# A change to a kernel

A Trainium2 kernel in raw Bass. Each change is traced through the code before it is run; then its result is given, and at the end why.

## The inputs

From the reference program:

~~~python
D_MODEL = 1024
BATCH = 1
SEQ = 512
DEPTH = 1
HEAD_DIM = 64
DIFF_HEADS = 4
DIFF_V_DIM = 2 * HEAD_DIM
DSA_HEADS = 4
DSA_LATENT = 128
DSA_V_DIM = 64
IDX_HEADS = 8
IDX_DIM = 32
DSA_TOPK_MAX = 256
MOBA_HEADS = 4
MOBA_BLOCK = 256
MOBA_TOPK_MAX = 3
N_BUCKETS = 32
MAX_DISTANCE = 128
N_BIAS_HEADS = DIFF_HEADS + DSA_HEADS + MOBA_HEADS
D_FF = 4 * D_MODEL
Q_BLOCK = 128
MOBA_Q_CHUNK = 32
EPS = 1e-6
A_Q = DIFF_HEADS * 2 * HEAD_DIM
A_K = DIFF_HEADS * 2 * HEAD_DIM
A_V = DIFF_HEADS * DIFF_V_DIM
B_Q = DSA_HEADS * DSA_LATENT
B_KV = DSA_LATENT
B_IQ = IDX_HEADS * IDX_DIM
B_IK = IDX_DIM
B_IW = IDX_HEADS
C_QKV = MOBA_HEADS * HEAD_DIM
G_COLS = 3 * D_MODEL
SPLIT_SIZES = (A_Q, A_K, A_V, B_Q, B_KV, B_IQ, B_IK, B_IW, C_QKV, C_QKV, C_QKV, G_COLS)
IN_COLS = A_Q + A_K + A_V + B_Q + B_KV + B_IQ + B_IK + B_IW + 3 * C_QKV + G_COLS
DEPTH_2 = 2
DEEPNORM_ALPHA = (2 * DEPTH_2) ** 0.25
DEEPNORM_BETA = (8 * DEPTH_2) ** -0.25
LN_EPS = 1e-5
CONV_CH = D_MODEL
def setup_inputs(seed=0):
    out = dict(first_inputs(seed))
    for name, value in second_inputs(seed + 1).items():
        if name != "x":
            out[name + "_2"] = value
    return out
def setup_inputs(seed=0):
    import zlib
    import numpy as np
    out = dict(_drawn_inputs(seed))
    spreads = {}
    factors = {'norm_mix': 4.771,
     'gate_b': 8.0,
     'diff_subln': 7.499,
     'dsa_kv_norm': 8.0,
     'norm_mlp': 3.163,
     'even_conv_b_2': 8.0,
     'even_conv_ln_g_2': 8.0,
     'even_conv_ln_b_2': 8.0,
     'even_ssm_conv_b_2': 8.0,
     'even_d_skip_2': 8.0,
     'even_ssm_norm_g_2': 8.0,
     'odd_head_norm_g_2': 8.0}
    for name, (base, spread) in spreads.items():
        noise = np.random.default_rng([zlib.crc32(name.encode()), seed]).standard_normal(out[name].shape)
        drawn = base * np.exp(spread * noise) if base else spread * noise
        out[name] = __import__('jax').numpy.asarray(drawn.astype(out[name].dtype))
    for name, factor in factors.items():
        out[name] = (out[name] * factor).astype(out[name].dtype)
    return out
~~~

## The kernel

This version passes the check below. Parts that the changes do not touch are left out, as marked.

~~~python
import math
from contextlib import ExitStack
import numpy as np
import concourse.bass as bass
from concourse import mybir
F32 = mybir.dt.float32
F32R = mybir.dt.float32r
ALU = mybir.AluOpType
ACT = mybir.ActivationFunctionType
AX = mybir.AxisListType
P = 128
D = 1024
S = 512
KC = D // P
NT = S // P
NEG = -1.0e30
TAKEN = -3.0e38
HEADS = 4
DH = 64
# ... lines 20 to 36 left out
CONV_W = 31
SSM_CONV = 4
SSM_HEADS = 16
# ... lines 40 to 45 stand in the diff
GLA_RANK = 16
MEM = 256
WC = 128
# ... lines 49 to 53 left out
ARENA = 25744
HALF = S // 2
HALVES = (slice(0, HALF), slice(HALF, S))
# ... lines 57 to 62 left out
O_PACKS = 12800
# ... lines 64 to 66 left out
ADA_LATE = 40
# ... lines 68 to 74 left out
NEAR = 8
ADA_AFTER = {1: 0, 4: 1, 7: 2, 10: 3}
ADA_SECOND = ADA_LATE + len(ADA_AFTER)
# ... lines 78 to 83 stand in the diff
    half = BUCKETS // 2
    large = half + (np.log(nf / np.float32(half)) / np.float32(math.log(128 / half)) * np.float32(half)).astype(np.int32)
    return np.where(n < half, n, np.minimum(large, BUCKETS - 1))
def shape_constants():
# ... lines 88 to 98 stand in the diff
    bucket = t5_bucket(dist)
    for m in range(width):
        onehot[bucket[m], m] = 1.0
    onehot[BUCKETS] = np.where(dist < 0, NEG, 0.0)
    return np.ascontiguousarray(square), onehot
# ... lines 104 to 106 left out
class Progress:
    def __init__(self, sem, name, known):
        self.sem, self.name, self.known = sem, name, known
        self.count, self.marks = 0, {}
    def up(self, *mark, by=1):
        self.count += by
        if mark:
            self.marks[mark] = self.count
        return by
# ... lines 116 to 120 left out
    def wait_ge(self, progress, *mark):
        value = mark[0] if isinstance(mark[0], int) else progress.at(*mark)
        if value > self.seen.get(progress.name, 0):
            self.seen[progress.name] = value
            self.e.wait_ge(progress.sem, value)
class Ring:
    def __init__(self, name, bufs, rings, after=None):
        self.bufs, self.after, self.known = bufs, after, rings.known and rings.known[name]
        self.place, self.freed, self.n = {}, {}, 0
        self.holds, self.out, self.before = [None] * len(bufs), set(), {}
# ... lines 131 to 149 left out
        self.before[key] = progress.name, count
# ... lines 151 to 159 left out
    def take(self, *key):
        while self.n % len(self.bufs) in self.out:
            self.n += 1
        i = self.n % len(self.bufs)
        self.n += 1
        freed = self.until(i)
        self.holds[i], self.place[key] = key, i
        return self.bufs[i], freed
    def of(self, *key):
        return self.bufs[0 if self.known is None else self.known["place"][key]]
    def free(self, progress, *key):
        self.freed[key] = progress.name, progress.count
# ... lines 172 to 184 left out
        self.low, self.halved, self.k0 = "dve", apart, 0
# ... lines 186 to 192 left out
VALUE_COLS = 2 * P
def value_units(name, w, c0, cols, x, tokens=S):
    made = []
    for j in range(cols // VALUE_COLS):
        for part in range(2):
            rows, c = slice(part * D // 2, (part + 1) * D // 2), c0 + j * VALUE_COLS
# ... lines 199 to 211 left out
def plan(A):
    w_in, even, odd, e_out = A["w_in"][0], A["even_w_in_2"][0], A["odd_w_in_2"][0], A["even_w_out_2"][0]
    ada = [Unit("ada", m, [A["ada_w"][0][:, m * P:(m + 1) * P]], split=False) for m in range(48)]
    rest = iter(ada[16:ADA_LATE])
# ... lines 216 to 293 left out
    for st in STEPS:
# ... lines 295 to 374 left out
        u.low = "pool"
# ... lines 376 to 378 left out
def program(nc, A, out, schedule):
    ctx = ExitStack()
    with ctx:
        def sb(name, shape, dtype=F32):
            return ctx.enter_context(nc.sbuf_tensor(name, shape, dtype))
# ... lines 384 to 391 left out
        d_again, d_rest = signal("again"), signal("rest")
# ... lines 393 to 405 left out
        high_slots = [sb(f"wh{i}", [P, SLOT_PITCH], F32R) for i in range(HIGH_SLOTS)]
        def two_views(name, words):
            start = -(-nc.sbuf_base // 32) * 32
            sb(name, [P, words + 8])
# ... lines 410 to 413 left out
        def raw_views():
            start = nc.sbuf_base
            assert start % (4 * P) == XH_START % (4 * P)
            sb("raws", [P, RAW_SLOTS * SLOT_PITCH])
# ... lines 418 to 420 left out
        raw_slots = raw_views()
        arena, arena_r = two_views("arena", ARENA)
# ... lines 423 to 429 stand in the diff
        sq = sb("sq", [P, 2, S])
        eps_t = sb("eps", [P, 4])
        lamb = sb("lamb", [P, 3 * P])
        modc = sb("modc", [P, 7 * KC])
        soft = sb("soft", [P, 64])
        gates = sb("gates", [P, 2, S])
# ... lines 436 to 443 stand in the diff
            assert off + n <= ARENA, (off, shape)
            v = (arena_r if r else arena)[:, off:off + n]
# ... lines 446 to 467 left out
        att4 = Ring("att4", banks[4:8], rings)
        sq_rings = {}
        before = None
        EVEN_SQ = ("conv", "g0", "g1")
        for st in ("mix", "n0", "r0", "r1", "conv", "g0", "g1") + tuple((i, j) for i in (1, 2) for j in range(3)):
# ... lines 473 to 479 left out
        packs, _ = area(O_PACKS, 6, P)
# ... lines 481 to 500 left out
        def columns(name, m, k):
            n, at, _ = col[name]
# ... lines 503 to 527 left out
        bias, o = area(o, 12, S)
# ... lines 529 to 535 left out
        row_tiles = [(name, h, qt) for name in "cb" for h in range(HEADS) for qt in range(NT)]
# ... lines 537 to 541 left out
        pick = stat
# ... lines 543 to 615 left out
        conv = val[:, :, 0:S]
        O_Z = o
        zT, o = area(o, KC, S)
        O_XBC = o
        xbc, o = area(o, XBC_C, S)
        O_RAW = o
        raw, o = area(o, 3, XW_)
        XP, o = area(o, SSM_HEADS, P)
        XW, o = area(o, SSM_HEADS, DH)
        ST, o = area(o, SSM_HEADS, P)
        BM, o = area(o, 2, P)
        CB, o = area(o, 2, P)
        sets = [area(o, 3, 4, P)[0], area(O_RAW, 3, 4, P)[0]]
        o += 12 * P
        tmp4, o = area(o, 2, S)
        dts, o = area(o, 8, 64)
        DE, o = area(o, SSM_HEADS)
# ... lines 633 to 638 stand in the diff
        pair = lambda a: a.rearrange("p (g two) d -> p g two d", two=2)
        v4 = lambda a: a.rearrange("p (c h) -> p c h", c=NT)
        qT, o = area(0, KC, S)
# ... lines 642 to 664 left out
        low, o = area(o, S)
        wg2, o = area(o, 512)
        again, _ = area(ARENA - S, S)
        KE = bcs
        gT, o = area(o, KC, S)
        dec, o = area(o, 4, 8)
# ... lines 671 to 678 left out
        out_bias, _ = area(o, D)
# ... lines 680 to 741 left out
        def chunk_of(u, k):
            if isinstance(u.x, str):
# ... lines 744 to 751 left out
                return y_high[:, k, :], y_low[:, k, :]
# ... lines 753 to 756 left out
        def sync_program(e):
            w = Once(e)
            e.dma_start(xin, A["x"][0].rearrange("(t p) n -> p t n", p=P)).then_inc(d_x.sem, d_x.up("x", by=16))
            w.wait_ge(pool, "packs zero")
            for name, _ in pack_lists[0]:
                n, at, rows = col[name]
                e.dma_start(packs[at:at + rows, n, :], pack_rows(name)).then_inc(d_pack[n].sem, d_pack[n].up("all", by=16))
# ... lines 764 to 770 stand in the diff
                        e.dma_start(packs[at:at + rows, n, :], pack_rows(name)).then_inc(d_pack[n].sem, d_pack[n].up("all", by=16))
                e.dma_start(packs[:, 3, :], conv_rows[0:P, :]).then_inc(d_pack[3].sem, d_pack[3].up("all", by=16))
                e.dma_start(packs[0:CONV_W * KC - P, 4, :], conv_rows[P:CONV_W * KC, :]).then_inc(
                    d_pack[4].sem, d_pack[4].up("all", by=16))
            for u in units:
# ... lines 776 to 790 left out
                for d in u.dram:
                    dst = chunks(flat(u, 0), u.kc, u.cols)[:, :, c:c + d.shape[1]]
                    e.dma_start(dst, d.rearrange("(k p) n -> p k n", p=P)).then_inc(
                        d_raw[u.raw].sem, d_raw[u.raw].up("unit", u.n, by=16))
                    c += d.shape[1]
            for t, half in OUT_ORDER:
                w.wait_ge(dve, "out", t, half)
                e.dma_start(out[0, t * P:(t + 1) * P, half * 512:(half + 1) * 512], ot_part(t, half)).then_inc(d_out.sem, d_out.up("all", by=16))
            w.wait_ge(d_out, "all")
            w.wait_ge(d_strip, "strip")
        def tensor_program(e):
# ... lines 802 to 853 left out
            def lead_products(us, half, sums=None, sums_at=4):
                hs = HALVES[half]
                outs = [(lin.of(*u.out) if half else bank_of(u))[:, hs] for u in us]
                for k in range(KC):
                    for u, b in zip(us, outs):
                        hi, lo = chunks(high_flat(u), u.kc, u.cols), chunks(flat(u, 1), u.kc, u.cols)
                        xh, _ = chunk_of(u, k)
# ... lines 861 to 870 left out
                for k, u, b in lows:
                    hi = chunks(high_flat(u), u.kc, u.cols)
                    _, xl = chunk_of(u, k)
# ... lines 874 to 1048 left out
            def run_units(steps):
                steps = list(steps)
                while steps:
# ... lines 1052 to 1064 left out
                    else:
                        group = [u, steps.pop(0)] if u.pair else [u]
# ... lines 1067 to 1158 left out
            for i in range(17):
                if i < 16:
                    h, qt = tiles[i]
                    for m in range(2):
                        rows = slice(DH * m, DH * (m + 1))
# ... lines 1164 to 1198 left out
            def block_out(h):
                if h % 2 == 0:
                    _, freed = att_out.take("o", "c", h // 2)
# ... lines 1202 to 1217 left out
            def row_scores(name, h, qt):
                if name == "c":
                    rows = slice(DH * (h % 2), DH * (h % 2 + 1))
# ... lines 1221 to 1284 left out
            w.wait_ge(*freed)
            w.wait_ge(dve, "adt")
# ... lines 1287 to 1302 stand in the diff
                b, freed = att4.take("y", st)
                w.wait_ge(*freed)
                w.wait_ge(dve, "xp", c, q4 // 2)
                w.wait_ge(dve, "dec", st)
                w.wait_ge(pool, "ce", st)
                w.wait_ge(pool, "scan zero")
                if c:
                    w.wait_ge(dve, "state", c - 1, q4 // 2)
                for half in range(2):
                    heads = [q4 * 4 + half * 2 + par for par in range(2)]
                    o_ = b[:, half * P:(half + 1) * P]
                    e.matmul(o_, XP[:, heads[0], :], DEC[:, heads[0] % 4, :], start=True, stop=False)
                    e.matmul(o_, XP[:, heads[1], :], DEC[:, heads[1] % 4, :], start=False, stop=False)
# ... lines 1316 to 1326 left out
            def scan_groups(c, g):
                cs = slice(c * P, (c + 1) * P)
                b, freed = lin.take("bc", c, g)
                w.wait_ge(*freed)
                w.wait_ge(dve, "xbc", 8 + g)
                w.wait_ge(dve, "xbc", 10 + g)
                e.transpose(b[:, 0:P], xbc[:, 8 + g, cs], ident)
                e.matmul(b[:, P:2 * P], xbc[:, 8 + g, cs], xbc[:, 10 + g, cs], start=True, stop=True).then_inc(
                    pe.sem, pe.up("bc", c, g))
# ... lines 1336 to 1360 left out
            for st in STEPS:
                c, q4 = divmod(st, 4)
# ... lines 1363 to 1623 left out
        def scalar_program(e):
# ... lines 1625 to 1628 left out
            def copy(o, i, *mark, scale=1.0):
                return e.activation(o, i, ACT.Copy, scale=scale).then_inc(act.sem, act.up(*mark))
# ... lines 1631 to 1634 left out
                e.activation(high_flat(u)[:, s], flat(u, 0)[:, s], ACT.Copy).then_inc(act.sem, act.up("high", u.n, i))
# ... lines 1636 to 1651 left out
                                act.sem, act.up("high", u.n, i))
# ... lines 1653 to 1669 left out
            def square(st, i, src, progress, *mark):
# ... lines 1671 to 1950 left out
            e.dma_start(ident, A["c_square"][:, 0:P]).then_inc(d_const.sem, d_const.up("const", by=16))
# ... lines 1952 to 2087 left out
            def modulated_high(k, half):
                hs = HALVES[half]
                w.wait_ge(dve, "scaled", 1, k, half)
                e.activation(XH[:, k, hs], mlp_in[:, k, hs], ACT.Identity, bias=shift(1, k), scale=1.0).then_inc(
                    act.sem, high_done("X2", k, half))
            half_norm("r0", plans["w_o", "tail"], plans[(0, "ff1"), "lead"], modulated_high)
            def mlp(st, column, bias=None):
# ... lines 2095 to 2099 left out
                def rest(n=2):
                    for _ in range(n):
                        if todo:
                            m = todo.pop(0)
                            w.wait_ge(pe, "product", st, order.index((len(order) // 7 - 1, 1)) if m < NEAR else len(order) - 1)
# ... lines 2105 to 2125 left out
            e.activation(prm[:, 1, :], prm[:, 1, :], ACT.Exp).then_inc(act.sem, act.up("a"))
# ... lines 2127 to 2134 left out
            def conv_out(*slot, before=None):
                for m in conv_ends[slot]:
# ... lines 2137 to 2139 left out
                    e.activation(conv[:, m, :], conv_bank[m % 2][:, :], ACT.Identity, bias=column("even_conv_b_2", m)).then_inc(
# ... lines 2141 to 2145 left out
                    e.activation(s, conv_bank[m % 2][:, :], ACT.Square, bias=column("even_conv_b_2", m)).then_inc(
# ... lines 2147 to 2150 left out
            def log1p_exp_minus(x, e_, u_, ln, key):
                w.wait_ge(dve, "minus abs", key)
                e.activation(e_, e_, ACT.Exp).then_inc(act.sem, act.up("exp", key))
# ... lines 2154 to 2157 left out
            for i, u in enumerate(plans["ev gv"]):
# ... lines 2159 to 2161 left out
                if i == 3:
                    flush()
                    log1p_exp_minus(dt_, sc1, sc2, sc3, "dt")
                if i == 6:
# ... lines 2166 to 2171 stand in the diff
                bb = att4.of("seg", st)[:, :].rearrange("p (a b) -> p a b", a=4)
                w.wait_ge(pe, "seg", st)
                if st >= 2:
                    w.wait_ge(pool, "ce", st - 2)
                    if st - 2 < 12:
                        w.wait_ge(dve, "de", st - 2)
                elif st == 1:
                    w.wait_ge(dve, "short conv", XBC_ORDER[XBC_FIRST - 1])
# ... lines 2180 to 2191 stand in the diff
                if c:
                    w.wait_ge(pe, "state", c - 1, g)
                    w.wait_ge(dve, "dec", 4 * (c - 1) + 2 * g + 1)
                copy(CB[:, g, :], b[:, P:2 * P], "cb", c, g)
                copy(BM[:, g, :], b[:, 0:P], "bm", c, g)
                lin.free(act, "bc", c, g)
            def group_square(g, j):
                w.wait_ge(dve, "yz", g * 4 + j)
                s = acc_q
                if j != (3 if g else 0):
                    ring = gate_ring if j in (1, 2) else sil
                    s, freed = ring.take("square", g, j)
# ... lines 2204 to 2220 left out
            for st in STEPS:
                c, q4 = divmod(st, 4)
# ... lines 2223 to 2262 left out
            def conv_silu(k):
                w.wait_ge(dve, "norm", "conv", k)
                e.activation(conv[:, k, :], conv[:, k, :], ACT.Identity, bias=column("even_conv_ln_b_2", k)).then_inc(
# ... lines 2266 to 2292 left out
            def layer_bias(st):
                def bias(k):
# ... lines 2295 to 2303 left out
            def cross_attention(stage):
# ... lines 2305 to 2314 left out
                def cross_end(hd, qt):
                    if qt == 0:
                        _, freed = pt_ring[li].take(hd)
# ... lines 2318 to 2381 left out
            e.activation(dec, dec, ACT.Exp, scale=1.0 / 16.0).then_inc(act.sem, act.up("dec"))
# ... lines 2383 to 2481 left out
        def vector_program(e):
# ... lines 2483 to 2490 left out
                    dve.sem, dve.up("low", u.n, i))
# ... lines 2492 to 2503 left out
                                dve.sem, dve.up("low", u.n, i))
# ... lines 2505 to 2608 left out
                                       op0=ALU.mult, op1=ALU.add).then_inc(dve.sem, dve.up("conv", m))
# ... lines 2610 to 2894 left out
                        e.tensor_scalar(acc, acc, 2.0 * NEG * 1e8, NEG, ALU.is_gt, ALU.mult).then_inc(dve.sem, dve.up("pick", qt))
# ... lines 2896 to 2915 left out
                        e.tensor_tensor(acc, acc, causal[:, S - (qt + 1) * P:S], ALU.add).then_inc(dve.sem, dve.up("index", qt))
# ... lines 2917 to 3101 left out
            def mlp(st, source, columns_):
# ... lines 3103 to 3109 left out
                def rest(n=2):
# ... lines 3111 to 3131 left out
            def final_low(k, half):
# ... lines 3133 to 3135 left out
                e.tensor_tensor(XL[:, k, hs], hT[:, k, hs], XH[:, k, hs].bitcast(F32), ALU.subtract).then_inc(
# ... lines 3137 to 3148 left out
            def step_widths(taps):
# ... lines 3150 to 3153 left out
                e.tensor_tensor(v4(dt_), v4(dt_), prm[:, 0, :].unsqueeze(1).to_broadcast([P, NT, 16]), ALU.add).then_inc(
                    dve.sem, dve.up("dt in"))
                w.wait_ge(dve, "dt in")
                e.tensor_scalar(sc1, dt_, -1.0, None, ALU.mult).then_inc(dve.sem, dve.up("minus dt"))
                w.wait_ge(dve, "minus dt")
                e.tensor_tensor(sc1, sc1, dt_, ALU.min).then_inc(dve.sem, dve.up("minus abs", "dt"))
                fill(2)
                w.wait_ge(act, "exp", "dt")
                e.tensor_scalar(sc2, sc1, 1.0, None, ALU.add).then_inc(dve.sem, dve.up("one plus", "dt"))
                w.wait_ge(dve, "one plus", "dt")
                e.scalar_tensor_tensor(out=sc1, in0=sc2, scalar=-1.0, in1=sc1, op0=ALU.add, op1=ALU.subtract).then_inc(
# ... lines 3165 to 3167 left out
                e.reciprocal(sc2, sc2).then_inc(dve.sem, dve.up("dt over"))
                fill(1)
                w.wait_ge(dve, "dt over")
                e.tensor_tensor(sc1, sc1, sc2, ALU.mult).then_inc(dve.sem, dve.up("dt error"))
                fill(1)
                w.wait_ge(dve, "dt error")
                e.tensor_tensor(sc4, sc3, sc1, ALU.subtract).then_inc(dve.sem, dve.up("dt log"))
                fill(1)
                w.wait_ge(dve, "dt log")
                e.scalar_tensor_tensor(out=dt_, in0=dt_, scalar=0.0, in1=sc4, op0=ALU.max, op1=ALU.add).then_inc(
# ... lines 3178 to 3180 left out
                w.wait_ge(act, "a")
                e.tensor_tensor(v4(adt), v4(dt_), prm[:, 1, :].unsqueeze(1).to_broadcast([P, NT, 16]), ALU.mult).then_inc(
                    dve.sem, dve.up("a dt"))
# ... lines 3184 to 3189 stand in the diff
                run_steps([u])
                if i == 3:
                    step_widths(list(slot_taps["gv", i]))
                elif i == 6:
                    b = att4.of("cumulated")
                    w.wait_ge(pe, "cumulated")
                    e.tensor_scalar(nacs, b[:, 0:64], -1.0, None, ALU.mult).then_inc(dve.sem, dve.up("nacs"))
                    for m, t in slot_taps["gv", i][:1]:
                        long_tap(m, t)
                    w.wait_ge(dve, "nacs")
                    e.tensor_tensor(dte, b[:, 64:128], nacs, ALU.add).then_inc(dve.sem, dve.up("dte"))
                    att4.free(dve, "cumulated")
                    for m, t in slot_taps["gv", i][1:]:
# ... lines 3203 to 3229 stand in the diff
                b = att4.of("y", st)
                w.wait_ge(pe, "y", st)
                for half in range(2):
                    m = q4 * 2 + half
# ... lines 3234 to 3237 left out
            def scan_inputs(c, g):
                dtc = dt_[:, c * 16:(c + 1) * 16].rearrange("p (g two) -> p g two", two=2)
                b = att4.of("xp", c, g)
                bb = b[:, :].rearrange("p (g two d) -> p g two d", two=2, d=DH)
# ... lines 3242 to 3245 left out
                for par in range(2):
                    e.tensor_tensor(pair(XP)[:, g * 4:g * 4 + 4, par, par * DH:(par + 1) * DH], bb[:, :, par, :],
                                    dtc[:, g * 4:g * 4 + 4, par].unsqueeze(2).to_broadcast([P, 4, DH]), ALU.mult).then_inc(
                        dve.sem, dve.up("xp", c, g))
                att4.free(dve, "xp", c, g)
            def scan_state(c, g):
                de = DE.rearrange("p (g two) -> p g two", two=2)
                b = att4.of("state", c, g)
                bb = b[:, :].rearrange("p (g two d) -> p g two d", two=2, d=DH)
# ... lines 3255 to 3258 left out
                for par in range(2):
                    e.tensor_tensor(half[par], half[par], de[:, g * 4:(g + 1) * 4, par].unsqueeze(2).to_broadcast([P, 4, DH]),
                                    ALU.mult).then_inc(dve.sem, dve.up())
                    decayed.append(dve.count)
                for par in range(2):
                    w.wait_ge(dve, decayed[par])
                    e.tensor_tensor(half[par], half[par], bb[:, :, par, :], ALU.add).then_inc(dve.sem, dve.up("state", c, g))
                att4.free(dve, "state", c, g)
            def group_input(m):
                w.wait_ge(dve, "y", 12 + m // 2)
                w.wait_ge(dve, "z", m)
                e.scalar_tensor_tensor(out=xbc[:, m, :], in0=zT[:, m, :], scalar=0.5, in1=xbc[:, m, :],
# ... lines 3271 to 3274 left out
                                       in1=stat[:, 2, :], op0=ALU.mult, op1=ALU.mult).then_inc(dve.sem, dve.up("y2", m))
            def group_low(m):
# ... lines 3277 to 3290 stand in the diff
            scan_decay(1)
            for m, t in end_taps[4:]:
                long_tap(m, t)
            run_steps(plans["ev xbc end"][1:])
            xbc_end(XBC_ORDER[-1])
            for st in STEPS:
# ... lines 3297 to 3303 stand in the diff
                    scan_decay(st + 1)
                if st == STEPS[-2]:
# ... lines 3306 to 3308 left out
                if q4 == 0:
                    scan_inputs(c, 1)
                elif c < NT - 1 and q4 == 1:
                    scan_state(c, 0)
                elif c < NT - 1 and q4 == 2:
# ... lines 3314 to 3347 left out
            def norm_of(st, src, g, fill, finish):
# ... lines 3349 to 3356 left out
                e.scalar_tensor_tensor(out=rstd, in0=b2[:, :], scalar=1.0 / D, in1=msq, op0=ALU.mult, op1=ALU.subtract).then_inc(
                    dve.sem, dve.up("var", st))
                att_now[0].free(dve, "q", st)
                def center(k):
                    e.tensor_tensor(src(k), src(k), mean, ALU.subtract).then_inc(dve.sem, dve.up("centered", st, k))
# ... lines 3362 to 3382 left out
            def conv_low(k):
                w.wait_ge(act, "xh", "X4", k)
                e.scalar_tensor_tensor(out=XL[:, k, :], in0=conv[:, k, :], scalar=0.5, in1=XH[:, k, :].bitcast(F32),
                                       op0=ALU.mult, op1=ALU.subtract).then_inc(dve.sem, dve.up("xl", "X4", k))
# ... lines 3387 to 3504 left out
            e.tensor_copy(dec, bcs.rearrange("p h (n c) -> p h n c", c=GLA_C)[:, :, :, GLA_C - 1]).then_inc(dve.sem, dve.up("dec"))
# ... lines 3506 to 3652 left out
        def gpsimd_program(e):
# ... lines 3654 to 3665 left out
                                pool.sem, pool.up("low", u.n, i))
# ... lines 3667 to 3721 left out
            e.dma_start(dl, A["diff_lambda"].rearrange("a b c -> a (b c)").to_broadcast([P, 256])).then_inc(
                d_lam.sem, d_lam.up("lam", by=16))
# ... lines 3724 to 3728 left out
            e.dma_start(strips, strip.unsqueeze(1).to_broadcast([12, COPIES, STRIP])).then_inc(d_strip.sem, d_strip.up("strip", by=16))
            w.wait_ge(d_strip, "strip")
            w.wait_ge(pe, "mod rows", len(MOD_ROWS) - 1)
            w.wait_ge(dve, "mod sum", 2 * KC - 1)
            for h in range(12):
                e.dma_start(bias[:, h, :], bass.AP(strips.tensor, h * COPIES * STRIP + P - 1, DESCENDING + [[1, S]])).then_inc(
                    d_bias.sem, d_bias.up("bias", h, by=16))
# ... lines 3736 to 3741 left out
            for h in range(4):
                e.dma_start(wuv[:, h, (h % 2) * DH:(h % 2) * DH + DH], A["dsa_w_uv"][0, h]).then_inc(
                    d_wuv.sem, d_wuv.up("all", by=16))
# ... lines 3745 to 3759 left out
            for j, name in enumerate(("even_dt_bias_2", "even_a_log_2", "even_d_skip_2")):
                e.dma_start(prm[:, j, :], A[name].to_broadcast([P, 16])).then_inc(d_prm.sem, d_prm.up("all", by=16))
# ... lines 3762 to 3781 left out
                        e.tensor_tensor(conv_q, conv_q, sq_rings["conv"].of("conv", m), ALU.add).then_inc(
                            pool.sem, pool.up("sumq", "conv", m))
# ... lines 3784 to 3788 left out
            def scan_decay(st):
                c, q4 = divmod(st, 4)
                E1, _, CE = (sets[st % 2][:, j, :, :] for j in range(3))
                w.wait_ge(act, "e1", st)
                if st >= 2:
                    w.wait_ge(pe, "y", st - 2)
                elif st == 1:
                    w.wait_ge(dve, "short conv", XBC_ORDER[-1])
# ... lines 3797 to 3802 stand in the diff
                w.wait_ge(act, "dte")
                if c:
                    w.wait_ge(pe, "state", c - 1, g)
                for par in range(2):
                    e.tensor_tensor(pair(XW)[:, g * 4:g * 4 + 4, par, :],
                                    pair(XP)[:, g * 4:g * 4 + 4, par, par * DH:(par + 1) * DH],
                                    dtec[:, g * 4:g * 4 + 4, par].unsqueeze(2).to_broadcast([P, 4, DH]), ALU.mult).then_inc(
                        pool.sem, pool.up("xw", c, g))
            for u in plans["ev xbc"]:
# ... lines 3812 to 3817 stand in the diff
            conv_inputs("xbc end")
            run_steps(plans["ev xbc end"][1:])
            for st in STEPS:
# ... lines 3821 to 3826 stand in the diff
                    scan_inputs(c + 1, 0)
                if st == STEPS[-4]:
# ... lines 3829 to 3831 left out
            def load_memory(li):
                e.dma_start(mem, A["mem_2"][0].rearrange("(t p) n -> p t n", p=P)).then_inc(d_mem[li].sem, d_mem[li].up("mem", by=16))
# ... lines 3834 to 3853 left out
            def load_final():
                w.wait_ge(pe, "unit", [u.n for u in plans[2, "ff2"] if u.x == ("f", 2, 1)][-1])
                for o, name in ((out_gain, "ln_g_2"), (out_bias, "ln_b_2")):
                    e.dma_start(o, A[name][1, 2:3, :].to_broadcast([P, D])).then_inc(d_final.sem, d_final.up("final", by=16))
            run((1, "out"))
            block_norm((1, 0), plans[(1, "out"), "tail"])
            run(((1, "q"), "lead"))
# ... lines 3861 to 3867 stand in the diff
            run("gla first")
            for i in range(4):
                run(("gla gate", i))
            for i in range(4):
                run(("gla decay", i))
# ... lines 3873 to 3895 left out
        with nc.Block() as block:
            @block.sync
            def _(e):
                sync_program(e)
            @block.scalar
            def _(e):
                scalar_program(e)
            @block.vector
            def _(e):
                vector_program(e)
            @block.gpsimd
            def _(e):
                gpsimd_program(e)
            @block.tensor
            def _(e):
# ... lines 3911 to 3919 left out
def kernel(**inputs):
    import concourse.bacc as bacc
    from concourse.bass_utils import run_bass_kernel_spmd
    square, onehot = shape_constants()
    arrays = {f"in_{name}": np.ascontiguousarray(inputs[name]) for name in _INS}
    arrays["in_c_square"], arrays["in_c_onehot"] = square, onehot
    def described(schedule):
        nc = bacc.Bacc("TRN2", target_bir_lowering=False, num_devices=1)
        A = {key[3:]: nc.dram_tensor(key, a.shape, mybir.dt.from_np(a.dtype), kind="ExternalInput").ap()
             for key, a in arrays.items()}
        A["strip"] = nc.dram_tensor("strip", (12, 640), F32, kind="Internal").ap()
        out = nc.dram_tensor("out", (1, S, D), F32, kind="ExternalOutput").ap()
        return nc, program(nc, A, out, schedule)
    nc, _ = described(described(None)[1])
    r = run_bass_kernel_spmd(nc, [arrays], core_ids=[0])
    return r.results[0]["out"]
~~~

## The check

Each version is built for the chip and then run in the instruction-level simulator with its race detector on. The run must end, and the outputs must be finite and agree with the reference within bounds. A version can fail by a data race, a semaphore race, a deadlock, NaN or inf, wrong values, a read of memory that it has not written, or a refusal by the build. The simulator fills memory that was never written with NaN and refuses most reads of bytes that still belong to an earlier tile. The race detector takes semaphore waits and drains, with what follows from them, as order. Queue order serves between TensorE's matmuls and transposes, except in the row-tile case below; on another engine it does not order a compute instruction's write after an earlier compute instruction's read, whatever the distance. It also counts as data races, when nothing orders them, two engines on one PSUM bank and 32-partition quadrant, reads included; two matmuls from different row tiles of one tiling mode into one bank and quadrant; and two Pool instructions in which different Q7 cores both read or both write the same 16 partitions, the cores being counted from each operand's start partition. A wait on an engine's compute instruction covers its earlier compute instructions. Most reads of SBUF or PSUM bytes last written under another tensor's name are refused, padding included.

## Change 1, to the kernel above

~~~diff
--- before.py
+++ after.py
@@ -40,6 +40,8 @@
 XBC = D + 2 * 2 * 128
 XBC_C = XBC // P
 EV_VAL, EV_GATE, EV_Z, EV_XBC, EV_DT = 0, D, 2 * D, 3 * D, 3 * D + XBC
+PICKS = 16
+DECAY_ROWS = 3 * SSM_HEADS
 GLA_HEADS = 4
 GLA_C = 64
 OD_Q, OD_K, OD_V, OD_G, OD_LOW = 0, 512, 1024, 2048, 3072
@@ -78,6 +80,7 @@
 STEPS = range(16)
 XBC_ORDER = (0, 1, 2, 3, 8, 10, 4, 5, 6, 7, 9, 11)
 XBC_FIRST = 10
+DECAY_AT = (8, 9, 10, 11)
 def t5_bucket(n):
     n = np.maximum(n, 0)
     nf = np.maximum(n, 1).astype(np.float32)
@@ -88,11 +91,15 @@
     i = np.arange(P)
     ident = np.eye(P, dtype=np.float32)
     upper = (i[:, None] <= i[None, :]).astype(np.float32)
-    seg_mask = np.where(i[:, None] <= i[None, :], 0.0, NEG).astype(np.float32)
+    picks = np.zeros((P, PICKS), np.float32)
+    rows = np.concatenate([i[:SSM_HEADS], i[2 * SSM_HEADS:3 * SSM_HEADS]])
+    for j in range(4):
+        picks[rows, j] = rows % 4 == j
+        picks[rows, 4 + j] = rows % SSM_HEADS // 4 == j
     again = np.tile((np.arange(S) % GLA_C != 0).astype(np.float32), (P, 1))
     causal = np.zeros((P, S), np.float32)
     causal[:, S - P:] = np.where(i[:, None] >= i[None, :], 0.0, NEG)
-    square = np.concatenate([ident, upper, seg_mask, causal, again], axis=1)
+    square = np.concatenate([ident, upper, picks, causal, again], axis=1)
     width = 640
     dist = (S - 1) - np.arange(width)
     onehot = np.zeros((BUCKETS + 1, width), np.float32)
@@ -423,7 +430,8 @@
         high_slots += [area_of(arena_r, O_LEAD + j * KC * WC) for j in range(LEAD)]
         raw_slots.append([area_of(a, O_LEAD + LEAD * KC * WC) for a in (arena, arena_r)])
         raw_slots += [[area_of(a, o) for a in (arena, arena_r)] for o in ADA_PLACES]
-        const = sb("const", [P, 3 * P + S])
+        const = sb("const", [P, 2 * P + PICKS + S])
+        group_pick = sb("group_pick", [P, 4], F32R)
         ones = sb("ones", [P, P])
         vec = sb("vec", [P, 6, P])
         stat = sb("stat", [P, 3, S])
@@ -436,8 +444,8 @@
         gbh = sb("gbh", [P, 24])
         ident = const[:, 0:P]
         upper = const[:, P:2 * P]
-        seg_mask = const[:, 2 * P:3 * P]
-        causal = const[:, 3 * P:3 * P + S]
+        head_pick = const[0:DECAY_ROWS, 2 * P:2 * P + 4]
+        causal = const[:, 2 * P + PICKS:2 * P + PICKS + S]
         banks = [ctx.enter_context(nc.psum_tensor(f"ps{i}", [P, 512], F32)) for i in range(8)]
         def area(off, *shape, r=False):
             n = int(np.prod(shape))
@@ -633,6 +641,9 @@
         conv_q, o = area(o, S)
         dt_, adt, nacs, dte, sc1, sc2, sc3, sc4 = (dts[:, j, :] for j in range(8))
         y_high = area(O_Z, KC, S, r=True)[0]
+        decay_rows = [zT[0:DECAY_ROWS, c, :] for c in range(NT)]
+        adt_thrice = zT[:, NT, 0:NT * DECAY_ROWS]
+        decay_split = [y_high[0:DECAY_ROWS, NT + c, :] for c in range(NT)]
         y_low = area(O_XBC, KC, S, r=True)[0]
         raw_ring = Ring("raw", [raw[:, j, :] for j in range(3)], rings)
         sil = Ring("sil", [tmp4[:, j, :] for j in range(2)], rings)
@@ -764,7 +775,7 @@
             e.dma_start(lamb[0:BUCKETS, 0:12], A["rel_bias"]).then_inc(d_table.sem, d_table.up("table", by=16))
             e.dma_start(onehot, A["c_onehot"]).then_inc(d_onehot.sem, d_onehot.up("onehot", by=16))
             def late_loads():
-                e.dma_start(const[:, P:], A["c_square"][:, P:3 * P + S]).then_inc(d_rest.sem, d_rest.up("rest", by=16))
+                e.dma_start(const[:, P:], A["c_square"][:, P:2 * P + PICKS + S]).then_inc(d_rest.sem, d_rest.up("rest", by=16))
                 for n in (1, 2):
                     for name, _ in pack_lists[n]:
                         _, at, rows = col[name]
@@ -1287,16 +1298,24 @@
             w.wait_ge(d_rest, "rest")
             e.matmul(b[:, 0:64], upper, adt, start=True, stop=True)
             e.matmul(b[:, 64:128], ones[:, :], adt, start=True, stop=True).then_inc(pe.sem, pe.up("cumulated"))
+            b, freed = att4.take("decay rows")
+            w.wait_ge(*freed)
+            w.wait_ge(dve, "adt thrice")
+            for c in range(NT):
+                last = e.matmul(b[0:DECAY_ROWS, c * P:(c + 1) * P],
+                                adt_thrice[:, c * DECAY_ROWS:(c + 1) * DECAY_ROWS],
+                                upper, start=True, stop=True)
+            last.then_inc(pe.sem, pe.up("decay rows"))
             run_units(gate_units[6:])
             run("ev xbc")
             def scan_decay(st):
                 b, freed = att4.take("seg", st)
                 w.wait_ge(*freed)
-                for j in range(4):
-                    hd = st * 4 + j
-                    last = e.matmul(b[:, j * P:(j + 1) * P], adt[:, hd:hd + 1].to_broadcast([P, P]), upper,
-                                    start=True, stop=True)
-                last.then_inc(pe.sem, pe.up("seg", st))
+                c, q4 = divmod(st, 4)
+                w.wait_ge(act, "group pick")
+                w.wait_ge(dve, "decay low", c)
+                e.matmul(b[:, :], group_pick[0:DECAY_ROWS, q4:q4 + 1].to_broadcast([DECAY_ROWS, P]), decay_split[c],
+                         start=True, stop=True).then_inc(pe.sem, pe.up("seg", st))
             def scan_output(st):
                 c, q4 = divmod(st, 4)
                 E1, DEC, CE = (sets[st % 2][:, j, :, :] for j in range(3))
@@ -2166,6 +2185,12 @@
                     round_ahead(nexts[u].n)
                     w.wait_ge(dve, "dte")
                     e.activation(dte, dte, ACT.Exp).then_inc(act.sem, act.up("dte"))
+                    w.wait_ge(d_rest, "rest")
+                    copy(group_pick[:, :], const[:, 2 * P + 4:2 * P + 8], "group pick")
+                if i in DECAY_AT:
+                    c = DECAY_AT.index(i)
+                    w.wait_ge(dve, "decay rows", c)
+                    copy(decay_split[c], decay_rows[c], "decay high", c)
                 conv_out("gv", i, before=nexts[u])
             def scan_decay(st):
                 E1, DEC, CE = (sets[st % 2][:, j, :, :] for j in range(3))
@@ -2180,12 +2205,16 @@
                 e.activation(E1, bb, ACT.Exp).then_inc(act.sem, act.up("e1", st))
                 if st < 2:
                     xbc_half(XBC_ORDER[XBC_FIRST - 1 + st])
-                w.wait_ge(dve, "seg", st)
+                if st >= 2:
+                    w.wait_ge(pe, "y", st - 2)
+                elif st == 1:
+                    w.wait_ge(dve, "short conv", XBC_ORDER[XBC_FIRST])
                 w.wait_ge(dve, "nacs")
                 for j in range(4):
                     hd = st * 4 + j
-                    e.activation(DEC[:, j, :], DEC[:, j, :], ACT.Exp, bias=nacs[:, hd:hd + 1]).then_inc(
+                    e.activation(DEC[:, j, :], bb[:, j, :], ACT.Exp, bias=nacs[:, hd:hd + 1]).then_inc(
                         act.sem, act.up("dec", st))
+                att4.free(act, "seg", st)
             def scan_groups(c, g):
                 b = lin.of("bc", c, g)
                 w.wait_ge(pe, "bc", c, g)
@@ -3184,6 +3213,9 @@
                 fill(1)
                 w.wait_ge(dve, "a dt")
                 e.tensor_scalar(adt, adt, -1.0, None, ALU.mult).then_inc(dve.sem, dve.up("adt"))
+                w.wait_ge(dve, "adt")
+                e.tensor_copy(adt_thrice.rearrange("p (c n h) -> p c n h", c=NT, n=3),
+                              v4(adt).unsqueeze(2).to_broadcast([P, NT, 3, SSM_HEADS])).then_inc(dve.sem, dve.up("adt thrice"))
                 fill(len(taps))
             conv_taps("gv", "lead")
             for i, u in enumerate(plans["ev gv"]):
@@ -3203,27 +3235,33 @@
                         long_tap(m, t)
                 else:
                     conv_taps("gv", i)
-            def scan_mask(st):
-                E1, DEC, _ = (sets[st % 2][:, j, :, :] for j in range(3))
-                bb = att4.of("seg", st)[:, :].rearrange("p (a b) -> p a b", a=4)
-                w.wait_ge(act, "e1", st)
-                if st >= 2:
-                    w.wait_ge(pe, "y", st - 2)
-                elif st == 1:
-                    w.wait_ge(dve, "short conv", XBC_ORDER[XBC_FIRST])
-                e.tensor_tensor(DEC, bb, seg_mask.unsqueeze(1).to_broadcast([P, 4, P]), ALU.add).then_inc(
-                    dve.sem, dve.up("seg", st))
-                att4.free(dve, "seg", st)
+                if i == 7:
+                    b = att4.of("decay rows")
+                    w.wait_ge(pe, "decay rows")
+                    for c in range(NT):
+                        e.tensor_tensor(decay_rows[c].rearrange("p (j t) -> p j t", j=4),
+                                        b[0:DECAY_ROWS, c * P:(c + 1) * P].unsqueeze(1).to_broadcast([DECAY_ROWS, 4, P]),
+                                        head_pick.unsqueeze(2).to_broadcast([DECAY_ROWS, 4, P]), ALU.mult).then_inc(
+                            dve.sem, dve.up("decay rows", c))
+                    att4.free(dve, "decay rows")
+                if i - 1 in DECAY_AT:
+                    c, low = DECAY_AT.index(i - 1), slice(2 * SSM_HEADS, DECAY_ROWS)
+                    w.wait_ge(act, "decay high", c)
+                    e.tensor_tensor(decay_split[c][low, :], decay_rows[c][low, :], decay_split[c][low, :].bitcast(F32),
+                                    ALU.subtract).then_inc(dve.sem, dve.up("decay low", c))
+            def scan_ends(st):
+                E1 = sets[st % 2][:, 0, :, :]
                 if st < 12:
                     q4 = st % 4
+                    w.wait_ge(act, "e1", st)
                     e.tensor_copy(DE[:, q4 * 4:q4 * 4 + 4], E1[:, :, P - 1]).then_inc(dve.sem, dve.up("de", st))
             def scan_decay(st):
                 c, q4 = divmod(st, 4)
                 DEC = sets[st % 2][:, 1, :, :]
                 w.wait_ge(act, "dec", st)
-                w.wait_ge(act, "cb", c, q4 // 2)
-                e.tensor_tensor(DEC, DEC, CB[:, q4 // 2, :].unsqueeze(1).to_broadcast([P, 4, P]), ALU.mult).then_inc(
-                    dve.sem, dve.up("dec", st))
+                w.wait_ge(pool, "cb", c, q4 // 2)
+                e.scalar_tensor_tensor(out=DEC, in0=DEC, scalar=1.0, in1=CB[:, q4 // 2, :].unsqueeze(1).to_broadcast([P, 4, P]),
+                                       op0=ALU.min, op1=ALU.mult).then_inc(dve.sem, dve.up("dec", st))
             def scan_output(st):
                 c, q4 = divmod(st, 4)
                 cs = slice(c * P, (c + 1) * P)
@@ -3277,14 +3315,14 @@
                 low_part(y_low[:, m, :], xbc[:, m, :], y_high[:, m, :], "y2", m)
             run("ev xbc")
             scan_inputs(0, 0)
-            scan_mask(0)
+            scan_ends(0)
             xbc_end(XBC_ORDER[XBC_FIRST - 1])
             scan_decay(0)
             end_taps = slot_taps["xbc end",]
             run_steps(plans["ev xbc end"][:1])
             for m, t in end_taps[:2]:
                 long_tap(m, t)
-            scan_mask(1)
+            scan_ends(1)
             xbc_end(XBC_ORDER[XBC_FIRST])
             for m, t in end_taps[2:4]:
                 long_tap(m, t)
@@ -3297,7 +3335,7 @@
                 c, q4 = divmod(st, 4)
                 taps_left = slot_taps["scan", st]
                 if st and st + 1 in STEPS:
-                    scan_mask(st + 1)
+                    scan_ends(st + 1)
                     for m, t in taps_left[:2]:
                         long_tap(m, t)
                     taps_left = taps_left[2:]
@@ -3797,6 +3835,10 @@
                 w.wait_ge(dve, "xbc", 10 + q4 // 2)
                 e.tensor_tensor(CE, E1, xbc[:, 10 + q4 // 2, c * P:(c + 1) * P].unsqueeze(1).to_broadcast([P, 4, P]),
                                 ALU.mult).then_inc(pool.sem, pool.up("ce", st))
+            def scan_groups(c, g):
+                w.wait_ge(act, "cb", c, g)
+                w.wait_ge(d_rest, "rest")
+                e.tensor_tensor(CB[:, g, :], CB[:, g, :], upper, ALU.mult).then_inc(pool.sem, pool.up("cb", c, g))
             def scan_inputs(c, g):
                 dtec = dte[:, c * 16:(c + 1) * 16].rearrange("p (g two) -> p g two", two=2)
                 w.wait_ge(dve, "xp", c, g)
@@ -3812,6 +3854,7 @@
                 run_steps([u])
                 if ("xbc", u.m) in conv_ends:
                     conv_inputs("xbc", u.m, before=following[u])
+            scan_groups(0, 0)
             scan_decay(0)
             scan_inputs(0, 0)
             run_steps(plans["ev xbc end"][:1])
@@ -3821,6 +3864,10 @@
                 c, q4 = divmod(st, 4)
                 if st + 1 in STEPS:
                     scan_decay(st + 1)
+                if q4 == 0:
+                    scan_groups(c, 1)
+                elif c < NT - 1 and q4 == 2:
+                    scan_groups(c + 1, 0)
                 if c < NT - 1 and q4 == 0:
                     scan_inputs(c, 1)
                 elif c < NT - 2 and q4 == 2:
@@ -3861,7 +3908,7 @@
             run((1, "q"))
             cross_attention(1)
             w.wait_ge(pe, *unit_mark(("ff2", 1), KC - 1))
-            e.dma_start(again, A["c_square"][:, 3 * P + S:3 * P + 2 * S]).then_inc(d_again.sem, d_again.up("again", by=16))
+            e.dma_start(again, A["c_square"][:, 2 * P + PICKS + S:2 * P + PICKS + 2 * S]).then_inc(d_again.sem, d_again.up("again", by=16))
             e.dma_start(wg2[0:GLA_RANK, :], A["odd_w_gate2_2"][0]).then_inc(d_wg2.sem, d_wg2.up("wg2", by=16))
             run(("gla", "lead"))
             run("gla low")
~~~

### Trace

1. Hunks in order.
- Constants: `PICKS=16`, `DECAY_ROWS=48`, `DECAY_AT=(8,9,10,11)`.
- `c_square`: the 128-column `seg_mask` becomes 16 columns of `picks`.
- SBUF: `const` goes from 896 to 784 words; new `group_pick` [128,4] F32R.
- Arena: `decay_rows` = zT chunks 0-3; `adt_thrice` = zT chunk 4, columns 0:192; `decay_split` = y_high chunks 4-7, at the same address as zT.
- SP and Pool loads: the column ranges of `const` and `again` move.
- PE: a new att4 taker, "decay rows"; `seg` becomes one F32R matmul per step.
- ACT: writes `group_pick` and "decay high"; DEC's Exp reads PSUM directly; ACT frees `seg`.
- DVE: "adt thrice", "decay rows" and "decay low" are new; `scan_mask` shrinks to `scan_ends`; `scan_decay` gains a min with 1.
- Pool: `scan_groups` multiplies CB by `upper` and signals "cb".

2. Host columns and loads. c_square is 128+128+16+512+512 = 1296 wide. `const[:, P:]` is 656 columns and the source `P:2P+16+S` is 128:784, also 656. `causal` starts at 272 in both. `again` loads 784:1296, 512 columns. All agree. SBUF shrinks by about 432 bytes per partition.

3. Is the algebra right? `adt_thrice` is laid out `(c n h)`, so chunk c owns columns 48c..48c+47, and column n·16+h holds adt of head h. The matmul with `upper` gives row r, column t: the cumulative adt of head r%16. K=128, M=48, N=128, four disjoint column ranges of one bank. Each is a complete start/stop product, so a later bit clear leaves the earlier data, as the Trainium skill's PSUM page says (bits are cleared, not data).
DVE multiplies by `head_pick`: rows 0-15 and 32-47 are 1 where r%4==j, rows 16-31 are 0. After the split, rows 0-15 hold the rounded value, 16-31 zero, 32-47 the remainder. `group_pick` selects r%16//4==q4. For st=0, j=0 that leaves rows 0 and 32, head 0. For st=6 (c=1,q4=2), j=3: rows 11 and 43, head 11; the old column was 6·4+3=27=16+11. For st=15, j=3: rows 15 and 47, head 15 of chunk 3. High plus remainder restores nearly fp32 precision.

4. Operand legality. "decay rows" on DVE has one PSUM input (`b[0:48]`) and one SBUF input at partition 0. "decay low" runs on partitions 32:48 with both SBUF inputs starting at 32, one quadrant. The tensor_copy has three free dimensions [4,3,16]. The seg matmul has K=48, M=128, N=512, one full bank, both operands F32R. `group_pick` was rounded by ACT's copy, exact for 0 and 1. `scan_groups` on Pool touches only CB and `const`, both SBUF. These are legal.

5. Is everything written before its read? `head_pick` arrives by `d_rest`: DVE waits `pe "decay rows"`, and PE waited `d_rest` just before "cumulated". ACT waits `d_rest` itself, and so does Pool. `group_pick`: PE waits `act "group pick"`. `decay_split` rows 0-31 come from ACT, rows 32-47 from DVE after `act "decay high"`; PE waits `dve "decay low", c`, which follows both.

6. `adt_thrice` (chunk 4) overlaps `decay_split[0]` (y_high chunk 4). Can ACT overwrite it too early? ACT's copy for c=0 waits `dve "decay rows", 0`, which waits `pe "decay rows"`, incremented by the last of the four matmuls that read it. Ordered. Each buffer is written and read under the same view, and the overlap is not read back under the other name.

7. Do z values meet `decay_split`? zT is z's home. The z units' place in the scan is left out, as is the earlier use of these arena bytes. `decay_split[c]` is last read by seg 4c+3, while y_high chunks are filled by `group_high` after "y" 12+m//2. The printed lines show no clash; the z writes cannot be placed from them.

8. gv loop, i=3..12. DVE i=3 makes "adt thrice"; PE waits for it before `gate_units[6:]`. DVE i=6 frees "cumulated", i=7 reads "decay rows" and frees the bank. ACT i=8 copies c=0, DVE i=9 subtracts; last, ACT i=11 and DVE i=12. Each wait points to an earlier slot, so no cycle. The list must reach i=12; its length is left out.

9. The att4 bank of `seg`. ACT is now its only reader: E1, then four Exps, then `att4.free(act, ...)` after the fourth increment. `scan_ends` reads E1 only. PE's next take waits that count. Closed.

10. Removed waits. DVE's `pe "y", st-2` guarded the DEC overwrite; ACT now holds it before writing DEC, and DVE's `scan_decay` waits `act "dec"`. For st=1, ACT waits `dve "short conv", XBC_ORDER[10]`, as DVE did. DE's rewrite after `scan_state`'s reads: those reads increment DVE and are waited as `decayed[par]` on the same queue. E1's reuse keeps ACT's wait on "de" st-2.

11. New cycle at st=1? ACT waits short conv of index 10, which DVE should issue after `scan_decay(0)`, which needs `pool "cb" 0,0`, which needs `act "cb" 0,0`. ACT's order of that copy is left out. However, ACT's `xbc_half(XBC_ORDER[10])` already stands before the new wait, and DVE's old `scan_decay(0)` also needed `act "cb"`; so the printed lines suggest the copy comes earlier. No cycle is shown.

12. Pool's CB. Calls: (0,0) before the loop, (0,1) at st=0, (1,0) at st=2, (1,1) at st=4, (2,0) at st=6, (2,1) at st=8, (3,0) at st=10, (3,1) at st=12: all eight. At st=2, ce 3 has been issued already, so outputs 2 and 3 can finish while Pool waits for cb (1,0). ACT stalls on Pool only at `scan_decay(6)` (ce 4), and step 4 on DVE already needs that cb. ACT's rewrite of CB waits `dve "dec", 4(c-1)+2g+1`, and that waited `pool "cb"`, so Pool's multiply is covered. No race.

13. Unmasked Exp. For i>t the argument is positive and can pass 88, giving inf in DEC. `min` with 1.0 gives 1, and CB's zero gives 0; no inf·0 arises, since the min comes first. For i≤t the true value is at most 1, so the min costs nothing. The outputs stay finite. The stated check asks for finite outputs; whether a transient inf in DEC would be objected to is not settled by the printed lines.

14. Weighing. No certain fault was found. The remaining risks are the transient inf in DEC, z's placement against `decay_split`, and earlier owners of the zT bytes. The riskiest new access is ACT's write of `decay_split[0]` over `adt_thrice`, closed by `w.wait_ge(dve, "decay rows", c)`. The forecast is a pass, with inf on the way as the first alternative.

Verdict before the run: it passes the check (chance of passing: 66 in 100).

### Result

The version produced NaN or inf.

~~~text
NonfiniteError: dt.float32@ps6_set+128:[[512, 128], [1, 128]]_acted has 50 nonfinite elements, 0.30517578125%
~~~

## Trying a fix

Step 13 found this fault and left it open. The message's `ps6` at +128, [128, 128], is the `j` = 1 quarter of a `seg` bank; 50 of its 16384 Exp results overflow. The later `min` cannot help. The clamp must precede Exp, on an engine that reads PSUM.

~~~diff
--- before.py
+++ after.py
@@ -2206,14 +2206,10 @@
                 if st < 2:
                     xbc_half(XBC_ORDER[XBC_FIRST - 1 + st])
-                if st >= 2:
-                    w.wait_ge(pe, "y", st - 2)
-                elif st == 1:
-                    w.wait_ge(dve, "short conv", XBC_ORDER[XBC_FIRST])
+                w.wait_ge(dve, "seg", st)
                 w.wait_ge(dve, "nacs")
                 for j in range(4):
                     hd = st * 4 + j
-                    e.activation(DEC[:, j, :], bb[:, j, :], ACT.Exp, bias=nacs[:, hd:hd + 1]).then_inc(
+                    e.activation(DEC[:, j, :], DEC[:, j, :], ACT.Exp, bias=nacs[:, hd:hd + 1]).then_inc(
                         act.sem, act.up("dec", st))
-                att4.free(act, "seg", st)
             def scan_groups(c, g):
                 b = lin.of("bc", c, g)
@@ -3251,8 +3247,17 @@
                                     ALU.subtract).then_inc(dve.sem, dve.up("decay low", c))
             def scan_ends(st):
-                E1 = sets[st % 2][:, 0, :, :]
+                E1, DEC, _ = (sets[st % 2][:, j, :, :] for j in range(3))
+                bb = att4.of("seg", st)[:, :].rearrange("p (a b) -> p a b", a=4)
+                w.wait_ge(act, "e1", st)
+                w.wait_ge(dve, "nacs")
+                if st >= 2:
+                    w.wait_ge(pe, "y", st - 2)
+                elif st == 1:
+                    w.wait_ge(dve, "short conv", XBC_ORDER[XBC_FIRST])
+                e.scalar_tensor_tensor(out=DEC, in0=nacs[:, st * 4:st * 4 + 4].unsqueeze(2).to_broadcast([P, 4, P]),
+                                       scalar=-1.0, in1=bb, op0=ALU.mult, op1=ALU.min).then_inc(dve.sem, dve.up("seg", st))
+                att4.free(dve, "seg", st)
                 if st < 12:
                     q4 = st % 4
-                    w.wait_ge(act, "e1", st)
                     e.tensor_copy(DE[:, q4 * 4:q4 * 4 + 4], E1[:, :, P - 1]).then_inc(dve.sem, dve.up("de", st))
             def scan_decay(st):
~~~

DVE writes min(`bb`, -`nacs`), so Exp with bias `nacs` sees at most zero, exactly zero where clamped. `upper` still clears the masked part of CB. The waits and bank handover match the old `scan_mask`, and the grouped `seg` matmul stays. One input is PSUM, the other SBUF. The remaining risk is unprinted: z writes or older data in the zT bytes, which the first failure may have hidden. Chance of passing: 77 in 100.

The patched version passed the check.

The run confirms that bounding the argument before Exp cures the fault; the patched version was not run on a chip. DVE again makes a PSUM pass per step, so ACT's direct Exp from the bank is given up; DVE's min frees the bank, where in change 1 it was held until ACT's fourth Exp. "Match the old `scan_mask`" omits an added `w.wait_ge(dve, "nacs")`. "On an engine that reads PSUM" binds only a clamp taken straight from the bank. `op0=ALU.min` in `scan_decay` stays, now unneeded.

## Why change 1 failed

The rule comes from the message: an activation result must be finite even when a later instruction discards it. Before the change, `scan_mask` added `seg_mask` (NEG) ahead of Exp. On a chip (not run), +inf would be cut to 1 by the min and then multiplied by CB's zero, so the code points to a correct result; only the checker objects.

The trace in hindsight. Step 13 reached the cause: "For i>t the argument is positive and can pass 88, giving inf in DEC." It then treated only final outputs as bound to be finite and left the intermediate as "not settled". Step 14 carried that over as a mere alternative. In this check an Exp that produces inf is already a failure, so the admission in step 13 should have decided the verdict.

The diff shows the exposure: `seg_mask` and its `ALU.add` before Exp are deleted, and the substitute `op0=ALU.min` sits after Exp, on another engine. Such a min is needed only because the Exp may leave its range. The size of the decay was not worked out; the trace had only "can pass 88".

The patched version keeps the arrangement that steps 6 and 7 examined (`decay_split` over zT) and passes, so it was not a fault in this check.

To carry over. When a change moves a mask from before an Exp to after it, bound the Exp's argument over the masked elements too: this simulator check rejects an infinite activation result even if a later min and a zero would discard it.
